# A change to a kernel

A Trainium2 kernel in raw Bass. Each change is traced through the code before it is run; then its result is given, and at the end why.

## The inputs

From the reference program:

~~~python
D_MODEL = 1024
BATCH = 1
SEQ = 512
DEPTH = 1
HEAD_DIM = 64
ATTN_HEADS = 8
ATTN_W = ATTN_HEADS * HEAD_DIM
CONV_W = 256
MEM_HEADS = 4
MEM_W = MEM_HEADS * HEAD_DIM
MIX_W = ATTN_W + CONV_W + MEM_W
N_MEM = 256
DILATED_PATTERNS = ((128, 1), (512, 4), (2048, 16))
ROPE_THETA = 500000.0
ROT_DIM = HEAD_DIM // 4
CONV_K = 31
FFN_CONV_K = 3
D_FF = 2816
IN_COLS = 3 * ATTN_W + 2 * CONV_W + MEM_W
SPLITS = (ATTN_W, 2 * ATTN_W, 3 * ATTN_W, 3 * ATTN_W + 2 * CONV_W)
NORM_EPS = 1e-6
NEG_INF = -1e30
DEPTH_2 = 2
FOX_HEADS = 8
NSA_HEADS = 8
NSA_KV_HEADS = 2
NSA_GROUP = NSA_HEADS // NSA_KV_HEADS
CMP_BLOCK = 32
CMP_STRIDE = 16
CMP_HIDDEN = 4 * HEAD_DIM
SEL_BLOCK = 64
SEL_TOPK = 16
WINDOW = 512
Q_BLOCK = 128
ROPE_DIM = HEAD_DIM // 4
D_FF_2 = 4 * D_MODEL
RMS_EPS = 1e-6
FORGET_BIAS_INIT = 3.0
FORCE_SCORE = 1e6
NEG_BIG = -1e30
FOX_W = FOX_HEADS * HEAD_DIM
NSA_W = NSA_HEADS * HEAD_DIM
KV_W = NSA_KV_HEADS * HEAD_DIM
D_IN = sum(SPLITS_2)
def setup_inputs(seed=0):
    out = dict(first_inputs(seed))
    for name, value in second_inputs(seed + 1).items():
        if name != "x":
            out[name + "_2"] = value
    return out
def setup_inputs(seed=0):
    import zlib
    import numpy as np
    out = dict(_drawn_inputs(seed))
    spreads = {}
    factors = {'mix_norm_g': 6.98,
     'mem_norm_g': 8.0,
     'q_norm_g': 8.0,
     'k_norm_g': 8.0,
     'mq_norm_g': 8.0,
     'mk_norm_g': 8.0,
     'conv_dw_b': 4.167,
     'conv_ln_g': 6.126,
     'conv_ln_b': 7.287,
     'ffn_norm_g': 3.717,
     'ffn_dw_b': 3.722,
     'norm_mix_2': 7.44,
     'b_forget_2': 5.378,
     'cmp_pos_2': 8.0,
     'cmp_b1_2': 8.0,
     'cmp_b2_2': 8.0,
     'norm_mlp_2': 3.831,
     'norm_final_2': 2.867}
    for name, (base, spread) in spreads.items():
        noise = np.random.default_rng([zlib.crc32(name.encode()), seed]).standard_normal(out[name].shape)
        drawn = base * np.exp(spread * noise) if base else spread * noise
        out[name] = __import__('jax').numpy.asarray(drawn.astype(out[name].dtype))
    for name, factor in factors.items():
        out[name] = (out[name] * factor).astype(out[name].dtype)
    return out
~~~

## The kernel

This version passes the check below. Parts that the changes do not touch are left out, as marked.

~~~python
import numpy as np
import concourse.bass as bass
from concourse import mybir
from contextlib import ExitStack
P = 128
S = 512
D = 1024
DC = D // P
HD = 64
NMEM = 256
CONV_K, CONV_W = 31, 256
HALO = CONV_K // 2
FF1, FF2 = 2816, 4096
LAYERS = 2
CMP_LEN, CMP_STEP = 32, 16
NCMP = (S - CMP_LEN) // CMP_STEP + 1
EPS = 1e-6
BIG = 1e30
TT = S // P
RING = 3
SINES_AT = 7
B_IN1, B_OUT1, B_UP1, B_DOWN1 = 0, 22, 30, 74
DOWN1_BLOCKS = 3
B_L = B_DOWN1 + DC * DOWN1_BLOCKS
# ... lines 25 to 29 left out
LAYER_BLOCKS = UPDOWN + 64
NBLOCKS = B_L + LAYERS * LAYER_BLOCKS
_PAR = [("mix_g", 8), ("mem_g", 8), ("q_g", 1), ("k_g", 1), ("mq_g", 1), ("mk_g", 1), ("inv_freq", 1),
# ... lines 33 to 37 left out
             (f"w2_k{_l}", 2 * P), (f"w2_v{_l}", P)]
PAR, _at = {}, 0
for _n, _w in _PAR:
    PAR[_n] = (_at, _w)
    _at += _w
NPAR = _at
EARLY = PAR["ffn_g"][0]
def build(nc, xT, memT, positions, wstream, params, fconst, bconst, lncount, trig2, out):
    dt = mybir.dt
    f32, f32r, bf16 = dt.float32, dt.float32r, dt.bfloat16
    ALU, ACT, AX = mybir.AluOpType, mybir.ActivationFunctionType, mybir.AxisListType
    ctx = ExitStack()
    with ctx:
        KIB = 1024
        base = 16512
        def at(name, shape, dtype, offset):
            return nc.alloc_sbuf_tensor_at(name, [P, *shape], dtype, offset=base + offset)
        def sem(name):
            return ctx.enter_context(nc.semaphore(name))
# ... lines 57 to 62 left out
        R = 84 * KIB
        T = R + 88 * KIB
# ... lines 65 to 67 left out
        qm = at("qm", [2, S], f32, R + 32 * KIB)
        km = at("km", [2, NMEM], f32, R + 36 * KIB)
        vm = at("vm", [2, 256], f32, R + 40 * KIB)
        conv_in = at("conv_in", [2, S + 2 * HALO], f32, R + 42 * KIB)
        lnr = at("lnr", [TT], f32, R + 59 * KIB)
        lni = at("lni", [TT], f32, R + 59 * KIB + 64)
        sqc = at("sqc", [2, S], f32, R + 83 * KIB)
        lny = at("lny", [2, S], f32, R + 83 * KIB)
        sqm = at("sqm", [2, NMEM], f32, R + 83 * KIB)
        accm = at("accm", [NMEM], f32, R + 85 * KIB)
        conv_acc = at("conv_acc", [2, S], f32, R + 47 * KIB)
        lnc = at("lnc", [TT, S], f32, R + 67 * KIB)
        srow = at("srow", [4, S], f32, R + 51 * KIB)
# ... lines 81 to 126 left out
        rt = at("rt", [S], f32, T + 4 * KIB)
# ... lines 128 to 130 left out
        acc = t1
# ... lines 132 to 135 left out
        yout = at("yout", [DC, S], f32, 52 * KIB)
        Q = T + 16 * KIB
# ... lines 138 to 147 left out
        rs = at("rs", [S], f32, Q + 64 + 1024 + 512)
        csc = at("csc", [2, 32], f32, Q + 64 + 1024 + 512 + 2048)
        assert base + Q + 64 + 1024 + 512 + 2048 + 256 <= nc.sbuf_usable_end
        ident, rot, headmean, mean1024, mean256 = (fc[:, i * P:(i + 1) * P] for i in range(5))
# ... lines 152 to 155 left out
        headsel = bc[:, 5 * P + 4 * 248:].rearrange("p (h n) -> p h n", h=8)
        def pcol(name, i=0, n=1):
            a = PAR[name][0] + i
            return par[:, a:a + n]
        ps = [ctx.enter_context(nc.psum_tensor(f"bank{i}", [P, S], f32)) for i in range(8)]
        w_loaded = [sem(f"w_loaded{i}") for i in range(RING)]
        zero_set, w_rounded, w_split, blocks_done = sem("zero_set"), sem("w_rounded"), sem("w_split"), sem("blocks_done")
        x_loaded = [sem(f"x_loaded{n}") for n in range(4)]
        mem_loaded, par_loaded, mask_loaded, pos_loaded, lnc_loaded = (
            sem(n) for n in ("mem_loaded", "par_loaded", "mask_loaded", "pos_loaded", "lnc_loaded"))
        norm_sq, norm_sum, norm_rt, norm_hi, norm_lo = (
            sem(n) for n in ("norm_sq", "norm_sum", "norm_rt", "norm_hi", "norm_lo"))
        par_early, fc_loaded, norm_cols = sem("par_early"), sem("fc_loaded"), sem("norm_cols")
        norm_acc, norm_ri, norm_row = sem("norm_acc"), sem("norm_ri"), sem("norm_row")
        csc_kept, trig_scaled = sem("csc_kept"), sem("trig_scaled")
        rs_kept, rs_applied, rope_in, gated = sem("rs_kept"), sem("rs_applied"), sem("rope_in"), sem("gated")
        act_took, dve_took, dve_chain, act_chain = (
            sem(n) for n in ("act_took", "dve_took", "dve_chain", "act_chain"))
        qk_sq, qk_sum, qk_var, qk_rt, qk_ri, qk_wide, qk_row, qk_raw, qk_final, rope_sum = (
            sem(n) for n in ("qk_sq", "qk_sum", "qk_var", "qk_rt", "qk_ri", "qk_wide", "qk_row", "qk_raw", "qk_final",
                             "rope_sum"))
# ... lines 177 to 198 left out
        TAKER = {"q": "dve", "k": "dve", "qm": "act", "km": "act", "v": "act", "vm": "act", "ga": "dve",
# ... lines 200 to 202 left out
        def tile(kind, i, block, n, bank=None):
            who = TAKER[kind]
            taken[who] += 1
            tiles.append((kind, i, block, n, len(tiles) % 4 if bank is None else bank, who, taken[who]))
            return len(tiles) - 1
# ... lines 208 to 210 left out
        QK = {t: e for e, t in enumerate(t for t in IN1 if tiles[t][0] in ("q", "k", "qm", "km"))}
        ROPE = {t: n for n, t in enumerate(t for t in IN1 if tiles[t][0] in ("q", "k"))}
        TURNED = {t: n for n, t in enumerate(t for t in IN1 if tiles[t][0] in ("v", "vm"))}
        def tokens(t):
            return NMEM if tiles[t][0] in ("km", "vm") else S
# ... lines 216 to 221 left out
        V_SEQ = {4: 0, 5: 1, 0: 2, 1: 3, 2: 4, 3: 5}
        LIN = []
# ... lines 224 to 240 left out
        def idx_of_rope(t):
            return tiles[t][1] + (4 if tiles[t][0] == "kr" else 0)
        def filled(t):
            return tiles[t][2] + tiles[t][3]
        def took(t):
            return (act_took if tiles[t][5] == "act" else dve_took), tiles[t][6]
        def first_sq(c):
            return sq[:, 0, :] if c == 0 else sq[:, 1, :] if c == DC - 1 else ps[6 + c % 2][:, :]
        def mem_sq(c):
            return sqm[:, c % 2, :] if c in (0, DC - 1) else ps[(6, 4)[c % 2]][:, 0:NMEM]
        NORM_AFTER = {2: OUT1, 3: DN1, 4: LIN[0]["out"], 5: LIN[0]["down1"], 6: LIN[1]["out"], 7: LIN[1]["down1"]}
        SCALED = {}
        for t in IN1[0:4] + UP1 + [t for ph in LIN for t in ph["in"] if tiles[t][0] in ("gate", "kz", "cmp", "v")]:
            SCALED[t] = len(SCALED) + 1
        NORM_G = {0: "mix_g", 1: "mem_g", 2: "ffn_g", 3: "norm_mix0", 4: "norm_mlp0", 5: "norm_mix1",
                  6: "norm_mlp1", 7: "norm_final"}
        T_ORDER = (0, 2, 1, 3)
        U1 = ([("b1", 2 * p + r, t) for p in range(4) for t in range(TT) for r in range(2)]
              + [("mem", 2 * p + r, t) for p in range(2) for t in range(TT) for r in range(2)])
        UF = [("fox", 2 * p + r, t) for p in range(4) for t in T_ORDER for r in range(2)]
        UN = [(k, p + 4 * r, t) for p in range(4) for both in ((0, 3), (1, 2)) for k in ("sel", "win")
# ... lines 262 to 268 left out
        NU = len(units)
        def width(u):
            kind, _, t = units[u][:3]
            return S if kind == "b1" else NMEM if kind == "mem" else P * (t + 1)
        LIN_OF = {FIRST["fox", l]: l for l in range(LAYERS)}
        GATED = ("sel", "win")
        def col_of(u):
            return (u + 16) % 64
        def s_bank(u):
            first = (2, 7, 0, 1) if units[u][3:] == (0,) else (0, 1, 2, 7)
            return ps[first[u % 4]]
        def in_place(u):
            return units[u][0] in GATED
        def exponentials(u):
            return s_bank(u)[:, 0:width(u)] if in_place(u) else prow[:, u % 4, 0:width(u)]
        def output(u):
            kind, h, t = units[u][:3]
            cols_ = slice(t * P, (t + 1) * P)
            if kind in ("b1", "mem"):
                c = h // 2 + (6 if kind == "mem" else 0)
                return mix_hi[:, c, cols_], mix_lo[:, c, cols_]
            if kind == "fox":
                return ya_hi[:, h // 2, cols_], ya_lo[:, h // 2, cols_]
            raise AssertionError(kind)
        def group_output(u):
            _, h, t = units[u][:3]
            t2 = units[u + 2][2]
            return [y[:, h % 4, :].rearrange("p (t n) -> p t n", n=P)[:, t:t2 + 1:t2 - t, :] for y in (yn_hi, yn_lo)]
        def outputs_before(u):
            pairs = sum(1 for v in range(0, u, 2) if units[v][0] not in GATED)
            return pairs + sum(1 for v in range(0, u, 4) if units[v][0] == "win")
        RUNS = [(RING, B_L + TURNS), (B_L + TURNS + 24, B_L + LAYER_BLOCKS + TURNS),
# ... lines 301 to 303 left out
        def _(sp):
            sp.dma_start(w_raw[:, 0, :], wstream[0]).then_inc(w_loaded[0], 16)
            for n in range(4):
                sp.dma_start(x[:, 2 * n:2 * n + 2, :], xT[:, 2 * n:2 * n + 2, :]).then_inc(x_loaded[n], 16)
            for s in range(1, RING):
                sp.dma_start(w_raw[:, s, :], wstream[s]).then_inc(w_loaded[s], 16)
            sp.dma_start(mem_x[:, :, :], memT).then_inc(mem_loaded, 16)
            def load(slot, b, unsplit_before=False):
                if unsplit_before:
                    sp.wait_ge(blocks_done, b + (1 - RING))
                else:
                    sp.wait_ge(w_split, b + (1 - RING))
                sp.dma_start(w_raw[:, slot, :], wstream[b]).then_inc(w_loaded[slot], 16)
            for b in range(RING, SINES_AT):
                load(b % RING, b)
            sp.wait_ge(trig_packed, 1)
            sp.wait_ge(trig_filled, 2)
            for n, full in enumerate((sin1, cos1)):
                for row in (0, 8, 64, 72):
                    sp.dma_start(full[row:row + 8, :].rearrange("f (a j) -> f a j", a=16),
                                 trig[:, n, :]).then_inc(trig_ready, 16)
            for b0, b1 in RUNS:
                b0 = max(b0, SINES_AT)
                with sp.Fori(0, (b1 - b0) // RING) as turn:
                    for j in range(RING):
                        load((b0 + j) % RING, turn * RING + (b0 + j))
                for b in range(b0 + (b1 - b0) // RING * RING, b1):
                    load(b % RING, b)
                if b1 < NBLOCKS:
                    with sp.Fori(0, 4) as turn:
                        for j in range(6):
                            load((b1 + j) % RING, turn * 6 + (b1 + j), unsplit_before=j in (3, 5))
        @block.gpsimd
        def _(pool):
            def split(slot, loads, b, first=False):
                pool.wait_ge(w_loaded[slot], loads * 16)
                if not first:
                    pool.wait_ge(blocks_done, b + (1 - RING))
                nc.gpsimd.tensor_tensor(w_hi[:, slot, :], w_raw[:, slot, :], zeros,
                                        ALU.add).then_inc(w_rounded, 1)
                pool.wait_ge(w_rounded, b + 1)
                nc.gpsimd.tensor_tensor(w_lo[:, slot, :], w_raw[:, slot, :], w_hi[:, slot, :].bitcast(f32),
                                        ALU.subtract).then_inc(w_split, 1)
            nc.gpsimd.memset(zero[:, :], 0.0).then_inc(zero_set, 1)
            nc.gpsimd.memset(cos1[:, :], 1.0).then_inc(trig_filled, 1)
            nc.gpsimd.memset(sin1[:, :], 0.0).then_inc(trig_filled, 1)
            zeros = bass.AP(zero[:, :].tensor, zero[:, :].offset, [zero[:, :].ap[0], [0, 1024]])
            pool.wait_ge(zero_set, 1)
            for s in range(RING):
                split(s, 1, s, first=True)
            def split_run(b0, b1):
                with pool.Fori(0, (b1 - b0) // RING) as turn:
                    for j in range(RING):
                        split((b0 + j) % RING, turn + ((b0 + j) // RING + 1), turn * RING + (b0 + j))
                for b in range(b0 + (b1 - b0) // RING * RING, b1):
                    split(b % RING, b // RING + 1, b)
            for n, (b0, b1) in enumerate(RUNS):
                split_run(b0, b1)
                if b1 < NBLOCKS:
                    with pool.Fori(0, 4) as turn:
                        for j in range(6):
                            slot, loads = (b1 + j) % RING, turn * 2 + ((b1 + j) // RING + 1)
                            if j in (0, 2):
                                pool.wait_ge(w_loaded[slot], loads * 16)
                                pool.wait_ge(w_split, turn * 6 + (b1 + j))
                                pool.sem_inc(w_rounded, 1)
                                pool.sem_inc(w_split, 1)
                            else:
                                split(slot, loads, turn * 6 + (b1 + j))
        @block.tensor
        def _(pe):
            last_on_bank = {}
            def linear(t, hi, lo, cols_, chunks, ready=None, first_chunk=0, last=True, base=0, part=None):
                kind, i, block_, n, bank, _, _ = tiles[t]
                c0, c1 = part or (0, chunks)
                if c0 == 0:
                    if bank in last_on_bank:
                        pe.wait_ge(*took(last_on_bank[bank]))
                    last_on_bank[bank] = t
                for c in range(c0, c1):
                    b_, j = block_ + (c + base) // 8, (c + base) % 8
                    if j == 0 or c == 0:
                        pe.wait_ge(w_split, b_ + 1)
                    if ready is not None:
                        pe.wait_ge(ready[0], ready[1] + c + 1)
                    wh, wl = w_hi[:, b_ % RING, j * P:(j + 1) * P], w_lo[:, b_ % RING, j * P:(j + 1) * P]
                    a_h, a_l = hi[:, first_chunk + c, 0:cols_], lo[:, first_chunk + c, 0:cols_]
                    nc.tensor.matmul(ps[bank][:, 0:cols_], wh, a_h, start=c == 0, stop=False)
                    nc.tensor.matmul(ps[bank][:, 0:cols_], wh, a_l, start=False, stop=False)
                    mm = nc.tensor.matmul(ps[bank][:, 0:cols_], wl, a_h, start=False, stop=c == chunks - 1)
                    if last and (j == 7 or c == chunks - 1):
                        mm.then_inc(blocks_done, 1)
            def linear_w1(t, half):
                kind, n, block_, _, bank, _, _ = tiles[t]
# ... lines 398 to 400 left out
                for c in range(8 * half, 8 * half + 8):
                    b_, j = block_ + c // 8 * 2, c % 8
                    if j == 0:
                        pe.wait_ge(w_split, b_ + 1)
                    mm = nc.tensor.matmul(ps[bank][:, 0:2 * NCMP], w_raw[:, b_ % RING, j * P:(j + 1) * P],
                                          cmp_g[:, n // 2, c * 2 * NCMP:(c + 1) * 2 * NCMP], start=c == 0, stop=c == 15)
                    if j == 7:
                        mm.then_inc(blocks_done, 1)
            def norm_mean(n, cols_=S):
                last = (DC - 1) % 2
                for part in range(2):
                    if part == 0:
                        pe.wait_ge(norm_acc, (DC - 2) * (n + 1))
                        if n == 1:
                            pe.wait_ge(rs_kept, 1)
                        elif n == 2:
                            pe.wait_ge(qk_final, len(QK))
                        elif n > 2:
                            pe.wait_ge(rs_kept, n - 1)
                    else:
                        pe.wait_ge(norm_sq, DC * (n + 1))
                    src = (sq if n != 1 else sqm)[:, last, :] if part else (acc if n != 1 else accm)[:, :]
                    for t in range(cols_ // P):
                        mm = nc.tensor.matmul(ps[7][:, t:t + 1], src[:, t * P:(t + 1) * P], mean1024[:, 0:1],
                                              start=part == t == 0, stop=part == 1 and t == cols_ // P - 1)
                mm.then_inc(norm_sum, 1)
            def norm_spread(n, cols_=S):
                pe.wait_ge(norm_ri, max(n, 1))
                for t in range(cols_ // P):
                    col = ri[:, t:t + 1]
                    mm = nc.tensor.matmul(ps[7][:, t * P:(t + 1) * P], bass.AP(col.tensor, col.offset, [col.ap[0], [0, P]]),
                                          ident, start=True, stop=True)
                mm.then_inc(norm_row, 1)
            def norm(n):
                norm_mean(n)
                norm_spread(n)
            def linear_pair(ta, tb, ready, n=None):
                for c in range(DC):
                    linear(ta, hn_hi, hn_lo, S, DC, ready, part=(c, c + 1))
                    linear(tb, hn_hi, hn_lo, S, DC, part=(c, c + 1))
                    if n is not None and c == 3:
                        norm_mean(n)
                if n is not None:
                    norm_spread(n)
            def turn_tile(src, bank, n, rows=P):
                for t in range(n):
                    mm = nc.tensor.transpose(ps[bank][:, t * rows:(t + 1) * rows], src[0:rows, t * P:(t + 1) * P],
                                             ident[0:rows, 0:rows])
                return mm
            def rotate(n, src, cols_=S):
                if 0 < n <= len(ROPE):
                    pe.wait_ge(rope_sum, n)
                elif n:
                    pe.wait_ge(roped, n - len(ROPE))
                nc.tensor.matmul(ps[5][:, 0:cols_], rot, src, start=True, stop=True).then_inc(rotated, 1)
            def scores(i, u0, freed):
                kind, w = units[i][0], width(i)
# ... lines 458 to 481 left out
            def turn(j, u0):
                for u in (j, j + 1):
                    pe.wait_ge(p_scaled, u + 1)
                    if u - 2 >= u0:
                        pe.wait_ge(p_kept, u - 1)
                    for c in range(width(u) // P):
                        mm = nc.tensor.transpose(ps[4 + u % 2][:, c * P:(c + 1) * P],
                                                 prow[:, u % 4, c * P:(c + 1) * P], ident)
                    mm.then_inc(p_turned, 1)
# ... lines 491 to 572 left out
            def conv_mean():
                pe.wait_ge(conv_taps, 2 * CONV_K)
                for c in range(2):
                    mm = nc.tensor.matmul(ps[3][:, :], mean256, conv_acc[:, c, :], start=c == 0, stop=c == 1)
                mm.then_inc(ln_sum, 1)
            def conv_variance():
                pe.wait_ge(ln_sq, 2)
                for t in range(TT):
                    for c in range(2):
                        mm = nc.tensor.matmul(ps[3][:, t:t + 1], sqc[:, c, t * P:(t + 1) * P], mean256[:, 0:1],
                                              start=c == 0, stop=c == 1)
                mm.then_inc(ln_sum, 1)
            def between1(i):
                if i == 4:
                    pe.wait_ge(ln_ri, 1)
                    for t in range(TT):
                        col = lni[:, t:t + 1]
                        mm = nc.tensor.matmul(ps[3][:, t * P:(t + 1) * P],
                                              bass.AP(col.tensor, col.offset, [col.ap[0], [0, P]]), ident,
                                              start=True, stop=True)
                    mm.then_inc(ln_row, 1)
# ... lines 594 to 606 left out
                if step == 4:
                    pe.wait_ge(c_prob, done + 1)
                    for g in range(2):
                        mm = nc.tensor.transpose(ps[3][:, g * P:(g + 1) * P],
                                                 cprob[:, 4 * g:4 * g + 4, :].rearrange("p a b -> p (a b)"), ident)
                    mm.then_inc(c_turned, 1)
            first_free = [took(IN1[19]), took(IN1[20]), took(IN1[21]), (qk_final, len(QK))]
            for i in range(len(IN1) + 2):
                if i < len(IN1):
                    t = IN1[i]
                    if tiles[t][0] in ("km", "vm"):
                        linear(t, mn_hi, mn_lo, NMEM, DC, (norm_lo, DC) if tiles[t][:2] == ("km", 0) else None)
                    elif i == 0:
# ... lines 620 to 624 left out
                    elif i == len(IN1) - 1:
                        linear(t, hn_hi, hn_lo, S, DC, part=(0, 6))
                        conv_variance()
                        pe.wait_ge(lnc_loaded, 16)
                        pe.wait_ge(qk_final, QK[IN1[15]] + 1)
                        scores(0, 0, first_free)
                        linear(t, hn_hi, hn_lo, S, DC, part=(6, DC))
# ... lines 632 to 685 left out
                linear(t, hid1_hi, hid1_lo, S, 22, (ff_lo, 0) if n == 0 else None)
            roped_n, v_done = len(ROPE), len(TURNED)
            for l in range(LAYERS):
                ph = LIN[l]
                jobs = ph["in"]
                on_bank = {tiles[t][4]: t for t in jobs}
                spare = (norm_row, 3 + 2 * l)
                first_free = [spare if b == 7 else took(on_bank[b]) for b in ((2, 7, 0, 1) if l == 0 else (0, 1, 2, 7))]
                for i in range(len(jobs) + 2):
                    if i == 0:
                        pe.wait_ge(mask_loaded, 16)
                    if i < len(jobs) and tiles[jobs[i]][0] == "w1":
                        if tiles[jobs[i]][1] % 2 == 0:
# ... lines 699 to 770 left out
                    if half == 0:
                        linear_pair(up[0], up[1], (norm_lo, DC * (4 + 2 * l)), 4 + 2 * l)
                    for t in up[2 * (1 - half):]:
                        linear(t, hn_hi, hn_lo, S, DC)
                    for n, t in enumerate(ph[f"down{half}"]):
                        linear(t, hid_hi, hid_lo, S, 16, (ff_lo, 22 + 32 * l + 16 * half) if n == 0 else None)
            norm(7)
        @block.scalar
        def _(act):
            A = nc.scalar.activation
            act.dma_start(par[:, 0:EARLY], params[:, 0:EARLY]).then_inc(par_early, 16)
            act.dma_start(fc[:, :], fconst).then_inc(fc_loaded, 16)
            def norm_first(n, src, hi):
                for c in range(DC):
                    if n == 0 and c % 2 == 0:
                        act.wait_ge(x_loaded[c // 2], 16)
                    if n == 0 and c == 0:
                        act.wait_ge(par_early, 16)
                    A(hi[:, c, :], src[:, c, :], ACT.Identity, scale=pcol(NORM_G[n], c)).then_inc(norm_hi, 1)
                    if n == 0 and c % 2 == 1:
                        if c > 1:
                            act.wait_ge(norm_lo, c - 1)
                        A(ps[5][:, :], src[:, c, :], ACT.Identity, scale=pcol(NORM_G[n], c)).then_inc(norm_gx, 1)
            def norm_first_squares(n, src):
                for c in range(DC):
                    if n == 0 and c >= 3:
                        act.wait_ge(norm_acc, c - 2)
                    elif n and c >= 2:
                        act.wait_ge(norm_acc, (DC - 2) * n + max(c - 2, 1))
                    A(first_sq(c) if n == 0 else mem_sq(c), src[:, c, :], ACT.Square).then_inc(norm_sq, 1)
            def norm_first_root(n, cols_=S):
                act.wait_ge(norm_sum, n + 1)
                A(rt[:, 0:cols_ // P], ps[7][:, 0:cols_ // P], ACT.Sqrt, bias=pcol("eps")).then_inc(norm_rt, 1)
            def norm(n, src):
                for c in range(DC):
                    act.wait_ge(dve_took, tiles[NORM_AFTER[n][c]][6])
                    if c >= 2:
                        act.wait_ge(norm_acc, (DC - 2) * n + max(c - 2, 1))
                    else:
                        act.wait_ge(norm_sum, n)
                    A(sq[:, c % 2, :], src[:, c, :], ACT.Square).then_inc(norm_sq, 1)
                act.wait_ge(norm_sum, n + 1)
                A(rt[:, 0:TT], ps[7][:, 0:TT], ACT.Sqrt, bias=pcol("eps")).then_inc(norm_rt, 1)
            def norm_ahead(n, ts_):
                for c in range(DC):
                    act.wait_ge(dve_took, tiles[ts_[c]][6])
                    A(hn_hi[:, c, :], x[:, c, :], ACT.Identity, scale=pcol(NORM_G[n], c)).then_inc(norm_hi, 1)
                    if c >= 2:
                        act.wait_ge(norm_acc, (DC - 2) * n + max(c - 2, 1))
                    else:
                        act.wait_ge(norm_sum, n)
                    A(sq[:, c % 2, :], x[:, c, :], ACT.Square).then_inc(norm_sq, 1)
                act.wait_ge(norm_sum, n + 1)
                A(rt[:, 0:TT], ps[7][:, 0:TT], ACT.Sqrt, bias=pcol("eps")).then_inc(norm_rt, 1)
                act.wait_ge(norm_row, n)
                A(rs[:, :], ps[7][:, :], ACT.Copy).then_inc(rs_kept, 1)
            def exp_row(u):
                kind, w = units[u][0], width(u)
                act.wait_ge(row_min, u + 1)
                src = srow[:, u % 4, :] if kind == "b1" else s_bank(u)[:, 0:w]
                k = col_of(u)
                ins = A(exponentials(u), src, ACT.Exp, scale=-1.0, bias=cols[:, 0, k:k + 1], accum_out=cols[:, 1, k:k + 1])
                if kind not in GATED:
                    ins.then_inc(row_exp, 1)
                else:
                    ins.then_inc(row_sum, 1)
                    act.wait_ge(row_sum, sum(1 for v in units[:u + 1] if v[0] in GATED))
                    _, h, t = units[u][:3]
                    a_ = 3 * h + (1 if kind == "sel" else 2)
                    A(cols[:, 3, k:k + 1], cols[:, 1, k:k + 1], ACT.Copy, scale=gates[:, t, a_:a_ + 1]).then_inc(row_exp, 1)
            def keep_turned(u):
                act.wait_ge(p_turned, u + 1)
                A(pT[:, u % 4, 0:width(u)], ps[4 + u % 2][:, 0:width(u)], ACT.Copy).then_inc(p_kept, 1)
            def attend(u0, u1, un=None, gate_tiles=()):
                for i in range(u0, u1 + 4 if un is None else un + 4, 2):
# ... lines 846 to 868 left out
            def compressed(u0, n):
                t, step = n // 8, n % 8
                done = TT * LIN_OF[u0] + t
                if step == 3:
                    act.wait_ge(c_shift, done + 1)
                    if t:
                        act.wait_ge(c_turned, done)
                    A(cprob[:, :, 0:NCMP], crow[:, 0:8 * NCMP].rearrange("p (h n) -> p h n", h=8), ACT.Exp,
                      scale=-1.0).then_inc(c_exp, 1)
                if step == 5:
                    act.wait_ge(c_turned, done + 1)
                    A(cprobT[:, t, :], ps[3][:, 0:256], ACT.Copy).then_inc(c_kept, 1)
# ... lines 881 to 994 left out
            for l in range(LAYERS):
# ... lines 996 to 1049 left out
                for half in range(2):
                    for i, t in enumerate(ph[f"up{half}"]):
# ... lines 1052 to 1057 left out
                        act.wait_ge(ff_sq, n - 21)
                        A(hid_hi[:, i, :], sq[:, n % 2, :], ACT.Copy).then_inc(ff_hi, 1)
            norm(7, x)
            for c in range(DC):
                act.wait_ge(out_full, c + 1)
                act.dma_start(out[:, c, :], yout[:, c, :]).then_inc(out_stored, 16)
            act.wait_ge(out_stored, 16 * DC)
        @block.vector
        def _(dve):
            V = nc.vector
            chain = [0]
            def link(ins):
                chain[0] += 1
                ins.then_inc(dve_chain, 1)
                dve.wait_ge(dve_chain, chain[0])
            def norm_add(n, c, cols_=S):
                dve.wait_ge(norm_sq, DC * n + c + 1)
                if c > 1:
                    dve.wait_ge(norm_acc, (DC - 2) * n + c - 1)
                run, q_ = (accm, sqm) if n == 1 else (acc, sq)
                V.tensor_tensor(run[:, 0:cols_], q_[:, 0, 0:cols_] if c == 1 else run[:, 0:cols_],
                                first_sq(c) if n == 0 else mem_sq(c) if n == 1 else q_[:, c % 2, 0:cols_],
                                ALU.add).then_inc(norm_acc, 1)
            def norm_inverse(n, cols_=S):
                dve.wait_ge(norm_rt, n + 1)
                V.reciprocal(ri[:, 0:cols_ // P], rt[:, 0:cols_ // P]).then_inc(norm_ri, 1)
            def scale(t):
                dve.wait_ge(blocks_done, filled(t))
                bank = ps[tiles[t][4]]
                V.tensor_tensor(bank[:, :], bank[:, :], rs[:, :], ALU.mult).then_inc(rs_applied, 1)
            def norm(n, src):
                norm_inverse(n)
                dve.wait_ge(norm_row, n)
                for c in range(DC):
                    V.scalar_tensor_tensor(out=yout[:, c, :], in0=src[:, c, :], scalar=pcol(NORM_G[n], c), in1=ps[7][:, :],
                                           op0=ALU.mult, op1=ALU.mult).then_inc(out_full, 1)
            def norm_low(n, src, hi, lo, chunks):
                for c in chunks:
                    dve.wait_ge(norm_hi, DC * n + c + 1)
                    V.scalar_tensor_tensor(out=lo[:, c, :], in0=src[:, c, :], scalar=pcol(NORM_G[n], c),
                                           in1=hi[:, c, :].bitcast(f32), op0=ALU.mult, op1=ALU.subtract).then_inc(norm_lo, 1)
            def norm_columns(n, cols_=S):
                a, b = (0, TT) if n == 0 else (TT, TT + cols_ // P)
                dve.wait_ge(norm_rt, n + 1)
                V.tensor_scalar(cols[:, 3, a:b], ps[7][:, 0:b - a], EPS, EPS, ALU.add, ALU.mult)
                V.reciprocal(cols[:, 2, a:b], rt[:, 0:b - a]).then_inc(norm_cols, 1)
            taps = [0]
            def conv_tap():
# ... lines 1106 to 1123 left out
            def between1(i):
                if i == 6:
                    dve.wait_ge(ln_row, 1)
                    for c in range(2):
                        V.scalar_tensor_tensor(out=lny[:, c, :], in0=conv_acc[:, c, :], scalar=pcol("ln_g", c),
                                               in1=ps[3][:, :], op0=ALU.mult, op1=ALU.mult).then_inc(ln_full, 1)
# ... lines 1130 to 1165 left out
            def scale_rows(j):
                kind, h, t = units[j][:3]
                k = col_of(j)
                r, total = cols[:, 2, k:k + 2], cols[:, 3 if kind in GATED else 1, k:k + 2]
                dve.wait_ge(row_exp, j + 2)
                link(V.reciprocal(r, total))
                for u in (j, j + 1):
                    V.tensor_scalar(prow[:, u % 4, 0:width(u)], exponentials(u), r[:, u - j:u - j + 1], None,
                                    ALU.mult).then_inc(p_scaled, 1)
            def write_output(j, hi, lo, n):
                dve.wait_ge(pv_done, outputs_before(j) + 1)
                src = ps[6][:, 0:n]
                if len(hi.shape) == 3:
                    src = src.rearrange("p (h n) -> p h n", n=P)
                V.tensor_copy(hi, src).then_inc(o_hi, 1)
                dve.wait_ge(o_hi, outputs_before(j) + 1)
                V.tensor_tensor(lo, src, hi.bitcast(f32), ALU.subtract).then_inc(o_lo, 1)
# ... lines 1183 to 1215 left out
            def add_residual(ts_, n=None):
                for m, t in enumerate(ts_):
                    dve.wait_ge(blocks_done, filled(t))
                    V.tensor_tensor(x[:, m, :], ps[tiles[t][4]][:, :], x[:, m, :], ALU.add).then_inc(dve_took, 1)
                    if n is not None and 2 <= m < DC - 1:
                        norm_add(n, m - 1)
                    if n is not None and n < 7:
                        dve.wait_ge(norm_hi, DC * n + m + 1)
                        V.scalar_tensor_tensor(out=hn_lo[:, m, :], in0=x[:, m, :], scalar=pcol(NORM_G[n], m),
                                               in1=hn_hi[:, m, :].bitcast(f32), op0=ALU.mult,
                                               op1=ALU.subtract).then_inc(norm_lo, 1)
                    if n is not None and m == DC - 1:
                        norm_add(n, m - 1)
            dve.wait_ge(par_early, 16)
            for c in range(DC):
                gx = ps[4 + c % 2][:, :]
                if c % 2 == 0:
                    dve.wait_ge(x_loaded[c // 2], 16)
                if c >= 2:
# ... lines 1235 to 1247 left out
            TWO_PI = 2 * np.pi
# ... lines 1249 to 1251 left out
            MAGIC = 12582912.0
            PI = 3.1415925
# ... lines 1254 to 1270 left out
            for i in range(len(IN1) + 2):
# ... lines 1272 to 1328 left out
                if 0 <= i - 2 < len(IN1) and IN1[i - 2] in QK:
# ... lines 1330 to 1333 left out
                    if t in ROPE:
# ... lines 1335 to 1339 left out
                        else:
                            V.tensor_tensor(k1[:, idx, :], ps[7][:, :], part[:, :], ALU.mult).then_inc(qk_final, 1)
                    elif kind == "qm":
                        dve.wait_ge(qk_raw, e + 1)
                        V.tensor_tensor(qm[:, idx, :], ps[7][:, :], qm[:, idx, :], ALU.mult).then_inc(qk_final, 1)
                    else:
                        dve.wait_ge(qk_raw, e + 1)
                        V.tensor_tensor(km[:, idx, :], ps[7][:, 0:w], km[:, idx, :], ALU.mult).then_inc(qk_final, 1)
                for _ in range(IN1_TAPS.get(i, 0)):
                    conv_tap()
            attend(0, len(U1))
            for c in range(2):
                dve.wait_ge(ln_hi, c + 1)
                V.tensor_tensor(mix_lo[:, 4 + c, :], lny[:, c, :], mix_hi[:, 4 + c, :].bitcast(f32),
                                ALU.subtract).then_inc(ln_lo, 1)
            add_residual(OUT1, 2)
            norm_inverse(2)
            dve.wait_ge(rs_kept, 2)
            for j in range(22 + 1):
                for k in range(2):
                    if j < 22:
                        scale(UP1[2 * j + k])
                    p_ = j - 1
# ... lines 1363 to 1382 left out
            for l in range(LAYERS):
                ph = LIN[l]
                dve.wait_ge(blocks_done, B_L + l * LAYER_BLOCKS)
                V.memset(kc[:, :, :], 0.0)
                V.memset(vbd[:, :, :], 0.0)
                link(V.memset(c3[:, :], 0.0))
                norm_inverse(3 + 2 * l)
                jobs = ph["in"]
                dve.wait_ge(trig2_loaded, 16 * (l + 1))
                V.tensor_copy(csc[:, :, 0:NCMP],
                              cs2[:, :, CMP_LEN - 1:CMP_LEN - 1 + CMP_STEP * (NCMP - 1) + 1:CMP_STEP]).then_inc(csc_kept, 1)
                dve.wait_ge(rs_kept, 3 + 2 * l)
                for i in range(len(jobs) + 2):
                    if 0 <= i - 2 < len(jobs) and tiles[jobs[i - 2]][0] in ("qr", "kr"):
# ... lines 1397 to 1491 left out
                for m in range(DC):
                    fox_, nsa_ = ph["mix"][m]
                    dve.wait_ge(blocks_done, filled(fox_))
                    if m:
                        dve.wait_ge(mix_full, DC * l + m)
# ... lines 1497 to 1501 left out
                    V.tensor_tensor(tmp[:, m % 3, :], mt[:, 0, :], mt[:, 1, :], ALU.add).then_inc(mix_full, 1)
                    dve.wait_ge(mix_rounded, DC * l + m + 1)
                    V.scalar_tensor_tensor(out=mx_lo[:, m, :], in0=tmp[:, m % 3, :], scalar=0.5,
                                           in1=mx_hi[:, m, :].bitcast(f32), op0=ALU.mult,
                                           op1=ALU.subtract).then_inc(mix_split, 1)
                add_residual(ph["out"], 4 + 2 * l)
                norm_inverse(4 + 2 * l)
                dve.wait_ge(rs_kept, 4 + 2 * l)
                for half in range(2):
                    up = ph[f"up{half}"]
                    for i in range(len(up) + 1):
                        n = 22 + 32 * l + 16 * half + i
                        if i < len(up):
                            dve.wait_ge(blocks_done, filled(up[i]))
                            if n >= 25:
                                dve.wait_ge(ff_sq, n - 24)
                            V.scalar_tensor_tensor(out=tmp[:, n % 3, :], in0=ps[tiles[up[i]][4]][:, :], scalar=0.0,
                                                   in1=rs[:, :], op0=ALU.max, op1=ALU.mult).then_inc(dve_took, 1)
                        if i:
                            dve.wait_ge(ff_hi, n)
# ... lines 1522 to 1525 left out
def _blocks(w, chunks=8):
    k, m = w.shape
    kc_, mt_ = k // P, m // P
    w = w.reshape(kc_, P, mt_, P).transpose(2, 1, 0, 3)
    pad = -kc_ % 8
    if pad:
        w = np.concatenate([w, np.zeros((mt_, P, pad, P), w.dtype)], axis=2)
    return w.reshape(mt_, P, (kc_ + pad) // 8, 1024).transpose(0, 2, 1, 3).reshape(-1, P, 1024)
# ... lines 1534 to 1536 left out
    at = {"ga": (glu, 0, 256), "gg": (glu, 128, 256), "q": (w, 0, P), "k": (w, 512, P), "v": (w, 1024, P),
          "qm": (w, 2048, P), "km": (kvm, 0, P), "vm": (kvm, 256, P)}
# ... lines 1539 to 1571 left out
    def put(name, a):
        at, w = PAR[name]
        par[:a.shape[0], at:at + w] = a
    def chunks(v):
        return v.reshape(-1, P).T
# ... lines 1577 to 1607 left out
def _inv_freq():
    f = np.float32
    return np.power(f(500000.0), -np.arange(0, 16, 2, dtype=f) / f(16)).astype(f)
# ... lines 1611 to 1645 left out
def kernel(**inputs):
# ... lines 1647 to 1650 left out
    arrays = {
        "xT": np.ascontiguousarray(i["x"][0].T.reshape(DC, P, S).transpose(1, 0, 2)),
        "memT": np.ascontiguousarray(i["mem"][0].T.reshape(DC, P, NMEM).transpose(1, 0, 2)),
        "positions": np.tile(i["positions"].reshape(16, 32), (8, 1)),
# ... lines 1655 to 1658 left out
    aps = [nc.dram_tensor(n, a.shape, mybir.dt.from_np(a.dtype), kind="ExternalInput").ap() for n, a in arrays.items()]
    out = nc.dram_tensor("out", (P, DC, S), mybir.dt.float32, kind="ExternalOutput").ap()
# ... lines 1661 to 1664 left out
~~~

## The check

Each version is built for the chip and then run in the instruction-level simulator with its race detector on. The run must end, and the outputs must be finite and agree with the reference within bounds. A version can fail by a data race, a semaphore race, a deadlock, NaN or inf, wrong values, a read of memory that it has not written, or a refusal by the build. The simulator fills memory that was never written with NaN and refuses most reads of bytes that still belong to an earlier tile.

## Change 1, to the kernel above

~~~diff
--- before.py
+++ after.py
@@ -41,6 +41,7 @@
     PAR[_n] = (_at, _w)
     _at += _w
 NPAR = _at
+WAKE = 18
 EARLY = PAR["ffn_g"][0]
 def build(nc, xT, memT, positions, wstream, params, fconst, bconst, lncount, trig2, out):
     dt = mybir.dt
@@ -71,6 +72,7 @@
         conv_in = at("conv_in", [2, S + 2 * HALO], f32, R + 42 * KIB)
         lnr = at("lnr", [TT], f32, R + 59 * KIB)
         lni = at("lni", [TT], f32, R + 59 * KIB + 64)
+        wake = at("wake", [S], bf16, R + 86 * KIB)
         sqc = at("sqc", [2, S], f32, R + 83 * KIB)
         lny = at("lny", [2, S], f32, R + 83 * KIB)
         sqm = at("sqm", [2, NMEM], f32, R + 83 * KIB)
@@ -159,7 +161,7 @@
             return par[:, a:a + n]
         ps = [ctx.enter_context(nc.psum_tensor(f"bank{i}", [P, S], f32)) for i in range(8)]
         w_loaded = [sem(f"w_loaded{i}") for i in range(RING)]
-        zero_set, w_rounded, w_split, blocks_done = sem("zero_set"), sem("w_rounded"), sem("w_split"), sem("blocks_done")
+        wake_set, zero_set, w_rounded, w_split, blocks_done = sem("wake_set"), sem("zero_set"), sem("w_rounded"), sem("w_split"), sem("blocks_done")
         x_loaded = [sem(f"x_loaded{n}") for n in range(4)]
         mem_loaded, par_loaded, mask_loaded, pos_loaded, lnc_loaded = (
             sem(n) for n in ("mem_loaded", "par_loaded", "mask_loaded", "pos_loaded", "lnc_loaded"))
@@ -248,6 +250,8 @@
             return sq[:, 0, :] if c == 0 else sq[:, 1, :] if c == DC - 1 else ps[6 + c % 2][:, :]
         def mem_sq(c):
             return sqm[:, c % 2, :] if c in (0, DC - 1) else ps[(6, 4)[c % 2]][:, 0:NMEM]
+        def adds_before(n):
+            return (DC - 2) * n + max(n - 2, 0)
         NORM_AFTER = {2: OUT1, 3: DN1, 4: LIN[0]["out"], 5: LIN[0]["down1"], 6: LIN[1]["out"], 7: LIN[1]["down1"]}
         SCALED = {}
         for t in IN1[0:4] + UP1 + [t for ph in LIN for t in ph["in"] if tiles[t][0] in ("gate", "kz", "cmp", "v")]:
@@ -406,6 +410,13 @@
                                           cmp_g[:, n // 2, c * 2 * NCMP:(c + 1) * 2 * NCMP], start=c == 0, stop=c == 15)
                     if j == 7:
                         mm.then_inc(blocks_done, 1)
+            def norm_rows(n):
+                pe.wait_ge(norm_acc, adds_before(n + 1))
+                if n == 2:
+                    pe.wait_ge(qk_final, len(QK))
+                else:
+                    pe.wait_ge(norm_rt, n)
+                nc.tensor.matmul(ps[7][:, :], mean1024, acc[:, :], start=True, stop=True).then_inc(norm_sum, 1)
             def norm_mean(n, cols_=S):
                 last = (DC - 1) % 2
                 for part in range(2):
@@ -413,10 +424,6 @@
                         pe.wait_ge(norm_acc, (DC - 2) * (n + 1))
                         if n == 1:
                             pe.wait_ge(rs_kept, 1)
-                        elif n == 2:
-                            pe.wait_ge(qk_final, len(QK))
-                        elif n > 2:
-                            pe.wait_ge(rs_kept, n - 1)
                     else:
                         pe.wait_ge(norm_sq, DC * (n + 1))
                     src = (sq if n != 1 else sqm)[:, last, :] if part else (acc if n != 1 else accm)[:, :]
@@ -431,17 +438,12 @@
                     mm = nc.tensor.matmul(ps[7][:, t * P:(t + 1) * P], bass.AP(col.tensor, col.offset, [col.ap[0], [0, P]]),
                                           ident, start=True, stop=True)
                 mm.then_inc(norm_row, 1)
-            def norm(n):
-                norm_mean(n)
-                norm_spread(n)
             def linear_pair(ta, tb, ready, n=None):
                 for c in range(DC):
                     linear(ta, hn_hi, hn_lo, S, DC, ready, part=(c, c + 1))
                     linear(tb, hn_hi, hn_lo, S, DC, part=(c, c + 1))
                     if n is not None and c == 3:
-                        norm_mean(n)
-                if n is not None:
-                    norm_spread(n)
+                        norm_rows(n)
             def turn_tile(src, bank, n, rows=P):
                 for t in range(n):
                     mm = nc.tensor.transpose(ps[bank][:, t * rows:(t + 1) * rows], src[0:rows, t * P:(t + 1) * P],
@@ -610,6 +612,9 @@
                         mm = nc.tensor.transpose(ps[3][:, g * P:(g + 1) * P],
                                                  cprob[:, 4 * g:4 * g + 4, :].rearrange("p a b -> p (a b)"), ident)
                     mm.then_inc(c_turned, 1)
+            pe.wait_ge(wake_set, 1)
+            for _ in range(WAKE):
+                nc.tensor.matmul(ps[3][:, :], wake[:, 0:P], wake[:, :], start=True, stop=True)
             first_free = [took(IN1[19]), took(IN1[20]), took(IN1[21]), (qk_final, len(QK))]
             for i in range(len(IN1) + 2):
                 if i < len(IN1):
@@ -689,7 +694,7 @@
                 ph = LIN[l]
                 jobs = ph["in"]
                 on_bank = {tiles[t][4]: t for t in jobs}
-                spare = (norm_row, 3 + 2 * l)
+                spare = (norm_rt, 4 + 2 * l)
                 first_free = [spare if b == 7 else took(on_bank[b]) for b in ((2, 7, 0, 1) if l == 0 else (0, 1, 2, 7))]
                 for i in range(len(jobs) + 2):
                     if i == 0:
@@ -774,7 +779,7 @@
                         linear(t, hn_hi, hn_lo, S, DC)
                     for n, t in enumerate(ph[f"down{half}"]):
                         linear(t, hid_hi, hid_lo, S, 16, (ff_lo, 22 + 32 * l + 16 * half) if n == 0 else None)
-            norm(7)
+            norm_rows(7)
         @block.scalar
         def _(act):
             A = nc.scalar.activation
@@ -805,25 +810,23 @@
                 for c in range(DC):
                     act.wait_ge(dve_took, tiles[NORM_AFTER[n][c]][6])
                     if c >= 2:
-                        act.wait_ge(norm_acc, (DC - 2) * n + max(c - 2, 1))
+                        act.wait_ge(norm_acc, adds_before(n) + max(c - 2, 1))
                     else:
                         act.wait_ge(norm_sum, n)
                     A(sq[:, c % 2, :], src[:, c, :], ACT.Square).then_inc(norm_sq, 1)
                 act.wait_ge(norm_sum, n + 1)
-                A(rt[:, 0:TT], ps[7][:, 0:TT], ACT.Sqrt, bias=pcol("eps")).then_inc(norm_rt, 1)
+                A(rt[:, :], ps[7][:, :], ACT.Sqrt, bias=pcol("eps")).then_inc(norm_rt, 1)
             def norm_ahead(n, ts_):
                 for c in range(DC):
                     act.wait_ge(dve_took, tiles[ts_[c]][6])
                     A(hn_hi[:, c, :], x[:, c, :], ACT.Identity, scale=pcol(NORM_G[n], c)).then_inc(norm_hi, 1)
                     if c >= 2:
-                        act.wait_ge(norm_acc, (DC - 2) * n + max(c - 2, 1))
+                        act.wait_ge(norm_acc, adds_before(n) + max(c - 2, 1))
                     else:
                         act.wait_ge(norm_sum, n)
                     A(sq[:, c % 2, :], x[:, c, :], ACT.Square).then_inc(norm_sq, 1)
                 act.wait_ge(norm_sum, n + 1)
-                A(rt[:, 0:TT], ps[7][:, 0:TT], ACT.Sqrt, bias=pcol("eps")).then_inc(norm_rt, 1)
-                act.wait_ge(norm_row, n)
-                A(rs[:, :], ps[7][:, :], ACT.Copy).then_inc(rs_kept, 1)
+                A(rt[:, :], ps[7][:, :], ACT.Sqrt, bias=pcol("eps")).then_inc(norm_rt, 1)
             def exp_row(u):
                 kind, w = units[u][0], width(u)
                 act.wait_ge(row_min, u + 1)
@@ -1073,7 +1076,7 @@
             def norm_add(n, c, cols_=S):
                 dve.wait_ge(norm_sq, DC * n + c + 1)
                 if c > 1:
-                    dve.wait_ge(norm_acc, (DC - 2) * n + c - 1)
+                    dve.wait_ge(norm_acc, adds_before(n) + c - 1)
                 run, q_ = (accm, sqm) if n == 1 else (acc, sq)
                 V.tensor_tensor(run[:, 0:cols_], q_[:, 0, 0:cols_] if c == 1 else run[:, 0:cols_],
                                 first_sq(c) if n == 0 else mem_sq(c) if n == 1 else q_[:, c % 2, 0:cols_],
@@ -1081,15 +1084,18 @@
             def norm_inverse(n, cols_=S):
                 dve.wait_ge(norm_rt, n + 1)
                 V.reciprocal(ri[:, 0:cols_ // P], rt[:, 0:cols_ // P]).then_inc(norm_ri, 1)
+            def norm_factor(n):
+                dve.wait_ge(norm_rt, n + 1)
+                V.reciprocal(rs[:, :], rt[:, :]).then_inc(rs_kept, 1)
             def scale(t):
                 dve.wait_ge(blocks_done, filled(t))
                 bank = ps[tiles[t][4]]
                 V.tensor_tensor(bank[:, :], bank[:, :], rs[:, :], ALU.mult).then_inc(rs_applied, 1)
             def norm(n, src):
-                norm_inverse(n)
-                dve.wait_ge(norm_row, n)
+                norm_factor(n)
+                dve.wait_ge(rs_kept, n)
                 for c in range(DC):
-                    V.scalar_tensor_tensor(out=yout[:, c, :], in0=src[:, c, :], scalar=pcol(NORM_G[n], c), in1=ps[7][:, :],
+                    V.scalar_tensor_tensor(out=yout[:, c, :], in0=src[:, c, :], scalar=pcol(NORM_G[n], c), in1=rs[:, :],
                                            op0=ALU.mult, op1=ALU.mult).then_inc(out_full, 1)
             def norm_low(n, src, hi, lo, chunks):
                 for c in chunks:
@@ -1224,8 +1230,9 @@
                         V.scalar_tensor_tensor(out=hn_lo[:, m, :], in0=x[:, m, :], scalar=pcol(NORM_G[n], m),
                                                in1=hn_hi[:, m, :].bitcast(f32), op0=ALU.mult,
                                                op1=ALU.subtract).then_inc(norm_lo, 1)
-                    if n is not None and m == DC - 1:
-                        norm_add(n, m - 1)
+                    if n is not None and m >= DC - 2:
+                        norm_add(n, m)
+            V.memset(wake[:, :], 0.0).then_inc(wake_set, 1)
             dve.wait_ge(par_early, 16)
             for c in range(DC):
                 gx = ps[4 + c % 2][:, :]
@@ -1353,7 +1360,7 @@
                 V.tensor_tensor(mix_lo[:, 4 + c, :], lny[:, c, :], mix_hi[:, 4 + c, :].bitcast(f32),
                                 ALU.subtract).then_inc(ln_lo, 1)
             add_residual(OUT1, 2)
-            norm_inverse(2)
+            norm_factor(2)
             dve.wait_ge(rs_kept, 2)
             for j in range(22 + 1):
                 for k in range(2):
@@ -1386,7 +1393,7 @@
                 V.memset(kc[:, :, :], 0.0)
                 V.memset(vbd[:, :, :], 0.0)
                 link(V.memset(c3[:, :], 0.0))
-                norm_inverse(3 + 2 * l)
+                norm_factor(3 + 2 * l)
                 jobs = ph["in"]
                 dve.wait_ge(trig2_loaded, 16 * (l + 1))
                 V.tensor_copy(csc[:, :, 0:NCMP],
@@ -1505,7 +1512,7 @@
                                            in1=mx_hi[:, m, :].bitcast(f32), op0=ALU.mult,
                                            op1=ALU.subtract).then_inc(mix_split, 1)
                 add_residual(ph["out"], 4 + 2 * l)
-                norm_inverse(4 + 2 * l)
+                norm_factor(4 + 2 * l)
                 dve.wait_ge(rs_kept, 4 + 2 * l)
                 for half in range(2):
                     up = ph[f"up{half}"]
~~~

### Trace

1. The hunks, in order.
- `WAKE = 18`: a constant.
- `wake`: [S] bf16, 1 KiB at R + 86 KiB.
- `wake_set`: a new semaphore.
- `adds_before(n)`: a new base for counts of `norm_acc`.
- `norm_rows(n)`: one fp32 matmul of `mean1024` and `acc` into `ps[7]`, incrementing `norm_sum`.
- `norm_mean`: loses its waits for n ≥ 2.
- PE `norm` is removed; `linear_pair` calls `norm_rows` and no `norm_spread`.
- PE start: wait on `wake_set`, then 18 matmuls into `ps[3]`.
- `spare`: (`norm_row`, 3+2l) becomes (`norm_rt`, 4+2l).
- `norm(7)` on PE becomes `norm_rows(7)`.
- ACT `norm` and `norm_ahead`: new counts, the whole of `rt` written, the copy into `rs` removed.
- DVE `norm_add`: new base. `norm_factor`: writes `rs`, increments `rs_kept`. DVE `norm` reads `rs` in place of `ps[7]`.
- `add_residual`: `norm_add(n, m)` for m ≥ 6.
- DVE start: memset of `wake`. Four calls of `norm_inverse` become `norm_factor`.

2. Who else owns the bytes of `wake`? It covers R+86 to R+87 KiB. `accm` covers 85 to 86 and `sqm` covers 83 to 85. `sqc` and `lny` are 4 KiB from 83, so both contain `wake`. The memset is the first DVE instruction, and PE reads after `pe.wait_ge(wake_set, 1)`. A later write of `sqc` prepares the variance, whose mean comes from `conv_mean`, issued on PE after the 18 matmuls; `mm.then_inc(ln_sum, 1)` fires on that later matmul. The Trainium skill's TensorE page states that matmuls start and complete in program order, so a writer of `sqc` behind `ln_sum` is behind every read of `wake`. The instruction that writes `sqc` is left out. Other buffers near 86 KiB are also left out, so nothing more is claimed.

3. Are the wake matmuls legal, and is `ps[3]` free? The stationary operand is [128,128] bf16, the moving one [128,512] bf16, the output 512 fp32: one bank. The zeros are written before being read. In the printed early code the other engines use `ps[4]` to `ps[7]` (`first_sq`, `gx`, `mem_sq`). The first projection on bank 3 starts with `start=c == 0`, which overwrites, and it sits on the same in-order PE.

4. Do the adds count right? `add_residual` first runs `norm_add(n, m-1)` for m = 2..6, giving c = 1..5. The new line adds c = 6 at m = 6 and c = 7 at m = 7. That is 7 adds per norm for n ≥ 2, with 6 each for norms 0 and 1. `adds_before`: n=2 gives 12, n=3 gives 18+1 = 19, n=7 gives 42+5 = 47, n=8 gives 48+6 = 54. The sum 12 + 6·7 = 54 agrees.

5. Can `sq` be overwritten early, or the loop jam? For n=3, base 19: c=2 waits for 20, the add that read both slots. c=4 waits for 21, which is add c=2, the last reader of slot 0. c=7 waits for 24, add c=5, the last reader of slot 1.
At m = 6 DVE does the residual, then `norm_add(3,5)`, then waits for `norm_hi`. ACT reaches c=6, rounds, needs 23 (adds 1 to 4, already done) and squares. DVE then meets `norm_sq` 8·3+7 for the new `norm_add(3,6)`. At m = 7 ACT needs `dve_took` of that tile and 24, both available, and the add of c=7 follows. There is no cycle. For n = 7 the rounding is absent and the same waits hold.

6. Is `acc` whole when PE reads it, and safe afterwards? `norm_rows(2)` waits for `adds_before(3)` = 19, the last add. The next norm's first add needs `norm_sq`, whose square at c = 0 and 1 waits `act.wait_ge(norm_sum, n)`, incremented by the matmul that read `acc`. `acc` is also `t1`; printed DVE work after the norm sits behind `norm_rt` n+1, which follows `norm_sum`. `mean1024` is a [128,128] slice used in the same role as `mean256` in `conv_mean`, so every partition receives the mean of every token.

7. Does bank 7 collide? `norm_rows(n)` for n > 2 waits `norm_rt` ≥ n. `norm_rt` counts norms 0, 1, 2, ..., so n means that norm n-1's Sqrt has read the bank. For n=2, `qk_final` guards the last DVE read of the first phase. Between norms 3 and 4, scores also use bank 7; the softmax results feed the mix and the output projection, and `norm_acc` 33 (`adds_before(5)` = 30+3) cannot be reached before those. The first score on bank 7 in layer l waits (`norm_rt`, 4+2l): norm 3+2l's Sqrt is done. `scores` is partly left out, but the printed pair passed to it is the right count.

8. Is PE stuck at c == 3 in `linear_pair`? It waits for residual adds of tiles m = 0..7 whose matmuls were issued earlier, and DVE needs no later PE work for them. Here `ready` needs `norm_lo`, incremented in the same DVE loop before its norm_add(n, 7). No circular wait.

9. Does `rs_kept` keep its numbering? Norm 0 gives 1 (`norm_mean(1)` waits for it), norms 2 to 6 give 2 to 6, norm 7 gives 7. DVE waits 1, 2, 3+2l, 4+2l and, in `norm(7)`, 7. All match. The increment moves from ACT to DVE for n = 2 to 6 and is new on DVE for n = 7, each behind `norm_rt` n+1, so norm 0's increment is long past and each level has one source.

10. Are there lost signals? `norm_row` now stops at norm 0's count and `norm_ri` likewise. Printed waiters on higher values were `norm_spread(n)` calls, ACT's `norm_row, n`, DVE's `norm` and `spare`; all are changed. `norm_spread` still serves norm 0 with value 1. Whether an omitted line waits on more cannot be read.

11. Is a full-width `rt` safe? Its declared extent is [S] fp32, 2 KiB at T + 4 KiB, and earlier writes in these norms used 16 bytes. ACT writes it after `norm_sum`; DVE reads all of it after `norm_rt`, then waits on `rs_kept`. The next Sqrt comes a whole phase later, behind `dve_took`. Aliases inside those 2 KiB lie in omitted lines, so this remains the weakest point. The same-engine read of `rs` after its write is covered by the explicit `rs_kept` waits; the Trainium skill's VectorE page says that its drain does not make such a read safe.

12. Does ACT run too far ahead without the wait on `norm_row`? Its printed feed-forward work still follows `ff_sq` and DVE tiles, which follow `blocks_done`. In `norm(7)`, `yout` is written only after `rs_kept` 7, behind every PE matmul of the kernel.

13. Weighing: the counts close at 54, the bank guards are renumbered consistently, and the mathematics is the same mean, root and reciprocal. The riskiest new access is the full write of `rt`, with its reader closed by `dve.wait_ge(norm_rt, n + 1)`; next is `wake` under `sqc`, closed by PE order and `ln_sum`. The forecast is a pass, with the residue in unseen layout.

Verdict before the run: it passes the check (chance of passing: 84 in 100).

### Result

The version passed the check. It also gave the right result on a Trainium2 chip.

## Why change 1 passed

A near version failed with a data race:

~~~text
PsumBankConflict: PSUM bank conflict (core 0): Activation WRITE(bank7) and the earlier PE WRITE(bank7) both use PSUM bank 7, partitions 0-31, and nothing orders them: the earlier instruction is PE instruction #20 and engine Activation is only synchronized with PE instructions through #0.
Prior Instruction I-702 :  PE Matmult out=[dt.float32@bank7_set:[[512, 128], [1, 512]]] in=[dt.bfloat16@wake_64_set:[[512, 128], [1, 512]], dt.bfloat16@wake_64_set:[[512, 128], [1, 128]]] start_tensor_calc=True stop_tensor_calc=True tile_size=(128, 128) tile_position=(0, 0) 
[cut]
~~~

From that version to this one:

~~~diff
--- before.py
+++ after.py
@@ -42,5 +42,5 @@
     _at += _w
 NPAR = _at
-WAKE = 20
+WAKE = 18
 EARLY = PAR["ffn_g"][0]
 def build(nc, xT, memT, positions, wstream, params, fconst, bconst, lncount, trig2, out):
@@ -615,5 +615,5 @@
             pe.wait_ge(wake_set, 1)
             for _ in range(WAKE):
-                nc.tensor.matmul(ps[7][:, :], wake[:, 0:P], wake[:, :], start=True, stop=True)
+                nc.tensor.matmul(ps[3][:, :], wake[:, 0:P], wake[:, :], start=True, stop=True)
             first_free = [took(IN1[19]), took(IN1[20]), took(IN1[21]), (qk_final, len(QK))]
             for i in range(len(IN1) + 2):
~~~

The place that could most easily break is the bank that the 18 added matmuls write. They wait only for `wake_set`, so other engines run beside them. At the start the printed code has ACT and DVE busy in other banks: `first_sq` returns `ps[6 + c % 2][:, :]` for c = 1 to 6, so ACT squares into banks 6 and 7, while `gx` takes banks 4 and 5, with ACT writing its product of `x` and the norm gain to `ps[5]`. The line `nc.tensor.matmul(ps[3][:, :], wake[:, 0:P], wake[:, :], start=True, stop=True)` keeps the new writes out of all four.

The near version wrote `ps[7]`. Its message names a PE matmul reading `wake` and an Activation write, both on bank 7, with Activation synchronized with PE only through #0. The Activation write is likely the first `first_sq` square that lands in `ps[7]`, at c = 1; the message as shown is cut before that instruction. No ACT wait printed before it depends on PE.

The rule comes from the message, and the Trainium skill's PSUM page agrees: two engines on one bank and quadrant need an order. The other diff line, 20 to 18 matmuls, adds no order.

The rest holds because `adds_before` gives 19 to 54 for n = 3 to 8, matching the seven adds per norm, and `rs_kept` keeps its numbers.

The trace in hindsight. The forecast was right. Step 3 decided it: it names banks 4 to 7 as used early and finds bank 3 free. One line of step 7 is wrong for norm 2: `qk_final` covers only the projection phase, since `s_bank` puts scores of `U1` on bank 7 after it. What orders those is the wait for `norm_acc` 19, whose adds come in `add_residual(OUT1, 2)`, after `attend(0, len(U1))` on DVE. The other printed steps hold. The counts recount: 12 + 6·7 = 54, base 19 for norm 3, 33 after norm 4. Step 2 rested partly on the unprinted writer of `sqc`, step 7 on the partly omitted `scores`, step 10 on omitted waiters and step 11 on omitted aliases of `rt`. The passing run settles those doubts for the simulator; the right result on the chip was reported as well. The closing ranking put `rt` and `wake` under `sqc` above the bank choice, which is where the near version failed.

To carry over. When warm-up matmuls are added at the start of a kernel, list every PSUM bank that other engines use before their first wait on PE, and check that the new output bank is none of them.
